# A change to a kernel

A Trainium2 kernel in Tile. Each change is traced through the code before it is run; then its result is given, and at the end why.

## The inputs

From the reference program:

~~~python
D_MODEL = 2048
BATCH = 1
SEQ = 256
DEPTH = 1
CHUNK = 64
Q_BLOCK = 128
EPS = 1e-6
ROPE_THETA = 10000.0
RET_HEADS = 8
RET_QK_DIM = 128
RET_V_DIM = 256
RET_QK_W = RET_HEADS * RET_QK_DIM
RET_V_W = RET_HEADS * RET_V_DIM
MLA_HEADS = 16
Q_LORA = 512
KV_LORA = 512
QK_NOPE = 128
QK_ROPE = 64
V_HEAD = 128
MLA_QK_DIM = QK_NOPE + QK_ROPE
MLA_V_W = MLA_HEADS * V_HEAD
D_FF = 4 * D_MODEL
IN_SPLITS = (RET_QK_W, RET_QK_W, RET_V_W, RET_V_W, Q_LORA, KV_LORA, QK_ROPE, D_MODEL, D_MODEL)
N_IN = sum(IN_SPLITS)
kernel_name = "hybrid_retention_mla_gated_encoder"
_drawn_inputs = setup_inputs
def setup_inputs(seed: int = 0) -> dict:
    key = jax.random.key(seed)
    ks = jax.random.split(key, 20)
    f32 = jnp.float32
    def nrm(k, shape, fan_in):
        return jax.random.normal(k, shape, f32) * (fan_in ** -0.5)
    def gain(k, shape):
        return 1.0 + 0.02 * jax.random.normal(k, shape, f32)
    x = jax.random.normal(ks[0], (BATCH, SEQ, D_MODEL), f32)
    start = jax.random.randint(ks[1], (BATCH, 1), 0, 4096, dtype=jnp.int32)
    positions = (start + jnp.arange(SEQ, dtype=jnp.int32)[None, :]).astype(jnp.int32)
    return {
        "x": x,
        "positions": positions,
        "norm_mix_g": gain(ks[2], (DEPTH, D_MODEL)),
        "w_in": nrm(ks[3], (DEPTH, D_MODEL, N_IN), D_MODEL),
        "ret_norm_g": gain(ks[4], (DEPTH, RET_V_W)),
        "w_ret_o": nrm(ks[5], (DEPTH, RET_V_W, D_MODEL), RET_V_W),
        "q_a_norm_g": gain(ks[6], (DEPTH, Q_LORA)),
        "w_q_b": nrm(ks[7], (DEPTH, Q_LORA, MLA_HEADS * MLA_QK_DIM), Q_LORA),
        "kv_a_norm_g": gain(ks[8], (DEPTH, KV_LORA)),
        "w_kv_b": nrm(ks[9], (DEPTH, KV_LORA, MLA_HEADS * (QK_NOPE + V_HEAD)), KV_LORA),
        "w_mla_o": nrm(ks[10], (DEPTH, MLA_V_W, D_MODEL), MLA_V_W),
        "w_out": nrm(ks[11], (DEPTH, D_MODEL, D_MODEL), D_MODEL),
        "norm_mlp_g": gain(ks[12], (DEPTH, D_MODEL)),
        "w_up": nrm(ks[13], (DEPTH, D_MODEL, D_FF), D_MODEL),
        "w_down": nrm(ks[14], (DEPTH, D_FF, D_MODEL), D_FF),
        "norm_f_g": gain(ks[15], (D_MODEL,)),
    }
def setup_inputs(seed=0):
    import zlib
    import numpy as np
    out = dict(_drawn_inputs(seed))
    spreads = {}
    factors = {'norm_mix_g': 3.887,
     'ret_norm_g': 22.912,
     'q_a_norm_g': 24.533,
     'kv_a_norm_g': 26.908,
     'norm_mlp_g': 12.366,
     'norm_f_g': 20.905}
    for name, (base, spread) in spreads.items():
        noise = np.random.default_rng([zlib.crc32(name.encode()), seed]).standard_normal(out[name].shape)
        drawn = base * np.exp(spread * noise) if base else spread * noise
        out[name] = __import__('jax').numpy.asarray(drawn.astype(out[name].dtype))
    for name, factor in factors.items():
        out[name] = (out[name] * factor).astype(out[name].dtype)
    return out
~~~

## The kernel

This version passes the check below. Parts that the changes do not touch are left out, as marked.

~~~python
import itertools
import math
from contextlib import ExitStack
import numpy as np
import concourse.bass as bass
import concourse.bacc as bacc
import concourse.tile as tile
from concourse import mybir
from concourse._compat import with_exitstack
from concourse.bass_utils import run_bass_kernel_spmd
F32 = mybir.dt.float32
F32R = mybir.dt.float32r
BF16 = mybir.dt.bfloat16
I32 = mybir.dt.int32
AF = mybir.ActivationFunctionType
ALU = mybir.AluOpType
P = 128
S = 256
D = 2048
KT = D // P
LORA = 512
LT = LORA // P
RH = 8
MH = 16
CHUNK = 64
DFF = 8192
FT = DFF // P
SU = 3
SJ = KT // 2
ST = SU * 1024 // P
EARLY, LATE = 6, 2
AHEAD = 4
PAIRED = 6
MAKE = 9, 2 * EARLY + 18
SUMS = (4, 7, 10), (0, 1, 2)
MANUAL = {getattr(mybir.EngineType, n) for n in ('Activation', 'DVE', 'PE', 'SP', 'Pool')}
SSF = 68
DP = FT // 2
KP = KT // 2
XC = 2, 10
EARLIES = 7, 15, 60
SEVEN = {"rg": ((2, 4, 5),), "rv": ((2, 4, 5), (2, 4, 5)), "gr": ((1, 3, 5, 6), (2, 4, 5)), "yr": ((2, 4, 5), (2, 4, 5)), "gm": ((3, 5, 6), (2, 4, 5))}
DS = (3, 6, 8, 11, 13, 16, 18, 20, 22, 24, 26), (3, 5, 7, 9, 11, 13, 15, 17, 19, 21, 23, 25, 27)
# ... lines 44 to 50 stand in the diff
EPS = 1e-6
QK_SCALE = float(192.0 ** -0.5)
LOWEST = -3.4e38
WARM = 8
MASKED = -3.0e38
MAGIC = 12582912.0
INV_2PI = float(np.float32(1.0 / (2.0 * math.pi)))
C1 = 6.25
C2 = 17.0 / 512.0
C3 = float(np.float32(2.0 * math.pi - C1 - C2))
PI_F = 3.1415925
V_MIX, V_RET, V_QA, V_KV, V_MLP, V_INV = 0, 16, 32, 36, 40, 56
N_VEC = 60
FIRSTS = 6
XN = (9, 13)
ANGLES = (0,) * 6 + (2,) * 8 + (0, 0)
FILL = 1, 1, 1, 1, 1, 1, 1, 1
LEAD = S + FIRSTS * P
C_ID, C_MASK = 0, 128
N_CONST = 512
def _consts():
    c = np.zeros((P, N_CONST), np.float32)
    c[:, C_ID : C_ID + P] = np.eye(P)
    p = np.arange(P)
    own = np.where(p[None, :] // CHUNK <= p[:, None] // CHUNK, 0.0, MASKED)
    c[:, C_MASK : C_MASK + 128] = own
    c[:, C_MASK + 256 : C_MASK + 384] = own
    return c
def _rope_cols():
    c = np.zeros((P, 4), np.float32)
    p = np.arange(P)
    inv64 = (10000.0 ** (-np.arange(64, dtype=np.float64) / 64)).astype(np.float32)
    inv32 = (10000.0 ** (-np.arange(32, dtype=np.float64) / 32)).astype(np.float32)
    c[:, 0] = np.tile(inv64, 2)
    c[:, 1] = np.tile(inv32, 4)
    c[:, 2] = np.where(p < 64, 1.0, -1.0)
    c[:, 3] = np.where(p % 64 < 32, 1.0, -1.0)
    return c
def _decay():
    lg = np.log(1.0 - 2.0 ** (-5.0 - np.arange(RH)))[None, :, None, None]
    m = np.arange(P)[:, None, None, None]
    n = np.arange(P)[None, None, None, :]
    diag = np.where(
        n // CHUNK < m // CHUNK, 0.0, np.exp(lg * np.abs(n - m))
    )
    diag = np.where(n // CHUNK > m // CHUNK, np.exp(lg * (n - m)), diag)
    off = np.exp(lg * (n + P - m))
    d = np.concatenate([diag, off], axis=2) * 128.0 ** -0.5
    return np.ascontiguousarray(d.reshape(P, RH, 256).astype(np.float32))
@with_exitstack
def block_kernel(ctx: ExitStack, tc: tile.TileContext, A):
    nc = tc.nc
    V, SC, G, PE = nc.vector, nc.scalar, nc.gpsimd, nc.tensor
    act = ctx.enter_context(tc.tile_pool(name="act", bufs=6))
    wp = ctx.enter_context(tc.tile_pool(name="wp", bufs=3))
    cp = ctx.enter_context(tc.tile_pool(name="cp", bufs=1))
    pmm = ctx.enter_context(tc.tile_pool(name="pmm", bufs=4, space=bass.MemoryType.PSUM))
    pat = ctx.enter_context(tc.tile_pool(name="pat", bufs=4, space=bass.MemoryType.PSUM))
    def big(name, dt=F32, shape=(P, KT, S)):
        return act.tile(list(shape), dt, tag="act16", name=name)
    class Pair:
        def __init__(self, name):
            self.t = [big(f"{name}{i}", F32R, (P, KT // 2, 2, S)) for i in range(2)]
        def both(self, k):
            return self.t[k // 8][:, k % 8].rearrange("p j n -> p (j n)")
        def hi(self, k, sl=slice(None)):
            return self.t[k // 8][:, k % 8, 0, sl]
        def lo(self, k, sl=slice(None)):
            return self.t[k // 8][:, k % 8, 1, sl]
        def span(self, k, n):
            b = self.t[k // 8][:, k % 8 : k % 8 + n]
            return b[:, :, 0], b[:, :, 1]
    class Lora:
        def __init__(self, t):
            self.t = t
        def both(self, k):
            return self.t[:, k].rearrange("p j n -> p (j n)")
        def hi(self, k, sl=slice(None)):
            return self.t[:, k, 0, sl]
        def lo(self, k, sl=slice(None)):
# ... lines 131 to 134 left out
        return pat.tile([P, 512], F32, tag="at", name=name)
# ... lines 136 to 138 left out
        dt, bufs = (F32, 5) if kind == "raw" else (F32R, 4)
        return wp.tile(shape, dt, tag=kind, bufs=bufs, name=f"{kind}{uid[0]}")
    def weights(src, shape, into=None):
        raw = wtile("raw", shape)
# ... lines 143 to 160 left out
    def t_unit(out, src, x):
        ws = [weights(src[:, half * HK : (half + 1) * HK], [P, HK, P]) for half in range(2)]
        for half, w in enumerate(ws):
            t_pass1(out, w, x, half * HK, HK, half == 0)
        for half, w in enumerate(ws):
# ... lines 166 to 175 left out
    def n_unit(outs, src, x, k0, nk, start, stop):
        for kh in range(0, nk, 2):
            w = weights(src[:, kh : kh + 2], [P, 2, 512])
            first, last = start and kh == 0, stop and kh == nk - 2
            for t, out in enumerate(outs):
                n_tile(out, w, x, t, k0 + kh, 2, first, last)
# ... lines 182 to 189 left out
    def combine(pair, j, o, pool=None):
        n = o.shape[1]
        if pool:
            x, q = (
                pool.tile([P, n, 2, 2, P], F32, tag=f"mix{i}", bufs=1, name=f"mix{i}{uid[0]}_{j}") for i in range(2)
# ... lines 195 to 197 left out
            x, q = wtile("raw", [P, n, 2, 2, P]), wtile("raw", [P, n, 4, P])
# ... lines 199 to 212 left out
    class Combos:
# ... lines 214 to 217 left out
        def make(self, c):
            if c % 2 == 0:
                self.t.append(big(f"{self.name}{c // 2}", F32R, (P, KT // 4, 2, 4, P)))
# ... lines 221 to 228 left out
    slot = [0]
    env = {}
    def rings(pool, more, sraw, forms, big=None):
        slot[0] = -1
# ... lines 233 to 246 left out
    class Step:
# ... lines 248 to 253 left out
            self.rb = wtile("raw", [P, 2, 512])
# ... lines 255 to 257 left out
                self.ra = wtile("raw", [P, 2, 512])
# ... lines 259 to 262 left out
        def prep(self, part):
            if part == 0:
                V.tensor_tensor(
                    out=self.fa, in0=self.rb[:, 1:].to_broadcast([P, 2, 512]), in1=self.ra, op=ALU.add
                )
                self.middle()
            r = (self.ra, self.fa, self.fb, self.rb[:, :1])[part]
            hi, lo = pair([P, r.shape[1], 512])
            split(hi, lo, r)
            self.ws[part] = hi, lo
            if part == 0:
                V.tensor_tensor(out=self.fb[:, 0], in0=self.fa[:, 0], in1=self.ra[:, 1], op=ALU.add)
                V.tensor_tensor(out=self.fb[:, 1], in0=self.fb[:, 0], in1=self.rb[:, 0], op=ALU.add)
        def middle(self):
            pass
        def mm(self, part):
# ... lines 279 to 283 left out
            first, last = self.j == 0, self.j == SJ - 1
            for f, i, o in PRODUCTS:
                if i == part:
                    ah, al = self.x.get(f, self.j)
                    q = self.qs[f]
                    PE.matmul(q, ah, hi[:, o], start=first, stop=False)
# ... lines 290 to 294 left out
    class Banks:
# ... lines 296 to 312 left out
    class Tokens:
        def __init__(self, pair, j, sets):
            self.pair, self.j, self.sets = pair, j, sets
# ... lines 316 to 318 left out
        mix = prep = cut = load
# ... lines 320 to 322 left out
        def get(self, f):
            if f in Combos.RAW:
                return self.block(*Combos.RAW[f])
            c = self.sets[self.j]
            return c[:, 0, Combos.FORM[f]], c[:, 1, Combos.FORM[f]]
    class Eight:
        def __init__(self, banks, src, h, into=None):
            self.banks, self.src, self.h, self.into, self.raw, self.ws = banks, src, h, into, {}, {}
        def load(self, part):
            if part == self.h.direct:
                self.h.load()
            self.raw[part] = wtile("raw", [P, 2, 512])
            nc.sync.dma_start(self.raw[part], self.src[:, 1:3] if part else self.src[:, 0::3])
        def prep(self, part):
            if part == 0:
                self.h.prep()
            if self.into:
                if part == 0:
                    self.over = big(f"over{uid[0]}", F32R, (P, 2, 2, 2, 512))
                hi, lo = self.over[:, part, 0], self.over[:, part, 1]
            else:
                hi, lo = pair([P, 2, 512])
            split(hi, lo, self.raw.pop(part))
            self.ws[part] = hi, lo
        def add(self, part, t, c):
            hi, lo = self.ws[part]
            i = c if part else 1 - c
            self.banks.add(ROLE[t, c], self.h.block(part, t), (hi[:, i], lo[:, i]))
        def mm(self, part):
            for t in range(2):
                for c in range(2):
                    self.add(part, t, c)
            self.ws.pop(part)
            self.after(part)
        def after(self, part):
            pass
    class Seven(Step):
        def __init__(self, banks, src, h, n, end=None):
            super().__init__(None, src, None, n, None, end)
            self.banks, self.h = banks, h
        def load(self, part):
            if part == 0:
                self.h.load()
            super().load(part)
        def prep(self, part):
            if part == 0:
                self.h.mix()
                self.h.prep()
            super().prep(part)
        def middle(self):
            self.h.cut()
# ... lines 374 to 385 left out
        banks.rest = {(0, 0): q5, (0, 1): e, (1, 0): f, (1, 1): t3}
# ... lines 387 to 394 left out
    later = []
    def soon(n):
        for entry in list(later):
            entry[0] -= 1
            if entry[0] < 0:
                later.remove(entry)
                entry[1]()
    def stream(parts, after):
        loaded = prepped = 0
        for n, (it, h) in enumerate(parts):
# ... lines 405 to 408 left out
            while prepped < min(len(parts), n + ahead + 1):
                parts[prepped][0].prep(parts[prepped][1])
# ... lines 411 to 414 left out
    def product(parts, name, src, x, sets, tmp, at, done, order):
        count = sum(isinstance(p, Seven) for p, h in parts if h == 0)
        for half in range(len(at)):
            banks = Banks(name, half, KP, len(at[half]))
            def end(banks=banks, half=half):
                sums = partial(banks, tmp)
                late = max(at[half]) > KP - 3
                later.extend([d if late else 2 * d + 1, lambda: next(sums)] for d in range(2))
            def last(part, banks=banks, half=half):
                if part:
                    for t in range(2):
                        for c in range(2):
                            later.append([2 * t + c, lambda t=t, c=c: done(banks, t, c, 2 * half + c)])
            s = list(range(len(sets)))[: len(at[half])]
            n = [j for j in order if j not in s]
            for m in range(KP):
                if m in at[half]:
                    j = s.pop(0)
                    st = Seven(banks, src[half, j], Tokens(x, j, sets), count, end if m == max(at[half]) else None)
                    parts += [(st, h) for h in range(4)]
                    count += 1
                else:
                    j = n.pop(0)
                    st = Eight(banks, src[half, j], Tokens(x, j, sets))
# ... lines 439 to 508 left out
    firsts = [(mmps if j < 4 else atps)(f"first{j}") for j in range(FIRSTS)]
# ... lines 510 to 512 left out
    def angles():
        V.tensor_copy(posf, posi)
        yield
        for j, (ang, kk) in enumerate(turned):
# ... lines 517 to 530 left out
    with tc.manual_schedule(engines=MANUAL):
        rows, turning = [], angles()
        def fetch(k):
            t = lead0[:, N_VEC:] if k == 0 else wtile("raw", [P, LEAD])
            d = N_VEC + k * LEAD
            cuts = {0: (-N_VEC, S, S + 3 * P, LEAD), 1: (0, S + 3 * P, LEAD)}.get(k, (0, LEAD))
            for c0, c1 in zip(cuts, cuts[1:]):
                o = N_VEC if k == 0 else 0
                nc.sync.dma_start((lead0 if k == 0 else t)[:, o + c0 : o + c1], A["lead"][:, d + c0 : d + c1])
            rows.append(t)
# ... lines 541 to 546 left out
        for k in range(KT):
            if k > 1:
                fetch(k)
            if k == 4:
                nc.sync.dma_start(posi, A["positions"].partition_broadcast(P))
            elif k == 10:
                nc.sync.dma_start(con, A["con"])
            if k in XN:
                r = XN.index(k)
                nc.sync.dma_start(xn[:, r], A["x"][r * P : (r + 1) * P])
# ... lines 557 to 572 left out
            for _ in range(ANGLES[k]):
                next(turning, None)
# ... lines 575 to 593 left out
    def table(j):
# ... lines 595 to 605 left out
        tabs.append((cos, sin))
# ... lines 607 to 623 left out
    class Turned:
        def __init__(self, u):
            self.u, self.raw, self.ws = u, {}, {}
        def load(self, part):
            self.raw[part] = wtile("raw", [P, HK, P])
            nc.sync.dma_start(self.raw[part], A["w_rqk"][self.u][:, part * HK : (part + 1) * HK])
        def prep(self, part):
            hi, lo = pair([P, HK, P])
            split(hi, lo, self.raw.pop(part))
            self.ws[part] = hi, lo
        def mm(self, part):
# ... lines 635 to 639 left out
            if part:
# ... lines 641 to 644 left out
                if i:
                    later.append([1, lambda: rope(qk[:, :, h], vals.pop(h), *tabs[0], 64)])
    vals = {}
    rv = big("rv", shape=(P, 2, D))
    def tokens(out, act):
        def done(banks, t, c, col):
            o = out[:, t, col * 512 : (col + 1) * 512]
            V.tensor_tensor(out=o, in0=banks.q[ROLE[t, c]], in1=banks.rest[t, c], op=ALU.add)
            later.append([1, lambda: SC.activation(o, o, act, scale=rx[:, t : t + 1])])
        return done
    def run(parts, after=lambda n: None):
        with tc.manual_schedule(engines=MANUAL):
            stream(parts, after)
            while later:
                soon(0)
    def room(name, more, sraw, big=None):
        ctx = ExitStack()
        pool = ctx.enter_context(tc.tile_pool(name=name, bufs=1))
        tmp = pool.tile([P, 4, 512], F32, name=f"{name}sums")
# ... lines 664 to 666 left out
    sums = big("sumsa", shape=(P, 8, 512))
    tmp = sums[:, :4]
    rings(None, 2, False, sums[:, 4:].rearrange("p (a b) n -> p a b n", a=2), spare)
    xs = [xc[:, i] for i in range(3)]
    parts = [(t, h) for t in map(Turned, range(FIRSTS, 2 * RH)) for h in range(2)]
    product(parts, "rv", A["w_rv"], x, xs, tmp, SEVEN["rv"], tokens(rv, AF.Copy), range(KP))
# ... lines 673 to 675 left out
    def gates(banks, t, c, col):
# ... lines 677 to 680 left out
        later.append([1, lambda: SC.activation(o, o, AF.Silu, scale=rx[:, t : t + 1])])
    product(parts, "rg", A["w_rg_s"], x, xs, tmp, SEVEN["rg"], gates, range(KP))
    making = iter([])
    def after(n):
# ... lines 685 to 692 left out
        next(making, None)
# ... lines 694 to 698 left out
    def n_cols(name, src, x, c, between=()):
        pss = [mmps(f"{name}{c}{t}") for t in range(2)]
        todo = iter(between)
        for kq in range(4):
            n_unit(pss, src[4 * c + kq], x, 4 * kq, 4, kq == 0, kq == 3)
            fn = next(todo, None)
# ... lines 705 to 708 left out
    def lora_norm(s, parts):
# ... lines 710 to 715 left out
        for i, (t, c0, ps) in enumerate(parts):
# ... lines 717 to 745 left out
    def compress():
        for t in range(2):
            pkv.append([mmps(f"kv{t}"), mmps(f"kw{t}")])
        for k in range(0, KT, 2):
            for half in range(2):
                w = weights(A["w_ckv"][k // 2, half], [P, 2, 288])
# ... lines 752 to 761 left out
    def queries():
        pcq.extend(atps(f"cq{t}") for t in range(2))
        for k in range(0, KT, 2):
            w = weights(A["w_cq"][k // 2], [P, 2, 512])
# ... lines 766 to 770 left out
            else:
                next(making, None)
# ... lines 773 to 782 left out
    if True:
        preps, sds, ons = {}, {}, {}
        def ret_gates():
            for g in range(2, RH // 2):
                pss = [mmps(f"rg{g}{t}") for t in range(2)]
                for kq in range(4):
                    for kh in range(2):
                        src = A["w_rg"][4 * g - 8 + kq][:, 2 * kh : 2 * kh + 2]
# ... lines 791 to 797 left out
        def ret_prep(h):
# ... lines 799 to 806 left out
            nc.sync.dma_start(dec, A["dec"][:, h])
# ... lines 808 to 829 left out
            on = rp.tile([P, 2, S], F32, tag="on", bufs=3, name=f"on{h}")
# ... lines 831 to 860 left out
        for h in range(RH):
            next(gates, None)
# ... lines 863 to 867 left out
            for _ in range(FILL[h]):
                next(gates, None)
            ret_values(h)
        next(kvs)
        next(kvs)
        ret_out(RH - 2)
        next(kvs)
        next(kvs)
# ... lines 876 to 878 left out
    for _ in range(4):
        next(kvs)
# ... lines 881 to 894 left out
    xs.append(xd[:, 0])
    parts = product([], "gr", A["w_gret"], x, xs, tmp, SEVEN["gr"], tokens(m1, AF.Sigmoid), range(KP))
    def after(n):
# ... lines 898 to 904 left out
        if n >= gm_at + 1:
            next(turning, None)
    product(parts, "yr", A["w_ret_o"], ry, [yc[:, i] for i in range(yc.shape[1])], tmp, SEVEN["yr"], gated, range(KP))
    gm_at = len(parts)
    gm = cc = None
    product(
        parts, "gm", A["w_gmla"], x, xs, tmp, SEVEN["gm"], lambda *a: tokens(gm, AF.Sigmoid)(*a), range(KP)
# ... lines 912 to 917 left out
    with ExitStack() as mctx:
# ... lines 919 to 927 left out
        for j, b in enumerate(sides):
# ... lines 929 to 931 left out
        for j, b in enumerate(sides):
# ... lines 933 to 936 left out
        def mla_scores(h):
# ... lines 938 to 949 left out
            for j, sl in enumerate(parts):
# ... lines 951 to 954 left out
            for j, sl in enumerate(parts):
# ... lines 956 to 960 left out
            for j, sl in enumerate(parts):
# ... lines 962 to 987 left out
        def mla_projections(g):
            j0 = 2 * (g % 2)
            raw = rope_pool.tile([P, 2, S], F32, tag="val", bufs=2, name=f"raw{g}")
            for i, ps in lora_pair(A["w_qpe"][g // 2, :, j0 : j0 + 2], cq, g == 0):
                join(raw[:, i], ps)
                if i:
# ... lines 994 to 996 left out
                    for j, b in enumerate(sides):
# ... lines 998 to 1007 left out
            for jj in range(2):
                js = slice(2 * jj, 2 * jj + 2)
                qh = []
                for i, ps in lora_pair(A["w_qn"][g, :, js], cq, g == jj == 0):
# ... lines 1012 to 1016 left out
                    qh.append((q0[:, :P], qs))
                    yield
                for i, ps in lora_pair(A["w_kn"][g, :, js], ckv, g == jj == 0):
# ... lines 1020 to 1027 left out
            for kh in range(2):
                n_unit(pss, A["w_v"][g, :, 2 * kh : 2 * kh + 2], ckv, 2 * kh, 2, kh == 0, kh == 1)
# ... lines 1030 to 1036 left out
        mob = [Banks("mo", half, KP, n) for half, n in enumerate((0, 4))]
        def mla_out_begin():
            rings(None, 0, False, None)
            todo = itertools.chain(*(combine(my, 2 * i, msets[:, 2 * i : 2 * i + 2]) for i in range(2)))
            for j in range(6):
                d = Eight(mob[0], A["w_mla_o"][0, j], Tokens(my, j, None))
                for part in range(2):
                    d.load(part)
                    d.prep(part)
                    d.mm(part)
                    if 2 * j + part >= MADE:
                        next(todo, None)
# ... lines 1049 to 1055 left out
        def mla_attention(g):
            plan = {}
            slots = SLOTS[g == 3]
            for fn, when in zip((mla_scores, mla_turn, mla_values), slots):
                for i in range(4):
                    plan.setdefault(when[i], []).append((fn, 4 * g + i))
# ... lines 1062 to 1065 left out
        def interleave(a, b):
            for _ in a:
                next(b, None)
# ... lines 1069 to 1084 left out
    def mlp_turn(c, jj, d, ps=atps):
        kt = 4 * c + 2 * jj
        pT = transposed(f"ht{c}{jj}", hn, kt, ps)
        def cut():
            for j in range(2):
                g = vec[:, V_MLP + kt + j : V_MLP + kt + j + 1]
                split(hT.hi(kt + j), hT.lo(kt + j), pT[:, j * S : (j + 1) * S], scale=g)
        later.append([d, cut])
    def merge_turn(c, jj, ps):
        kt = 4 * c + 2 * jj
        pT = transposed(f"mt{c}{jj}", gm, kt, ps)
        later.append([1, lambda: split(*mg.span(kt, 2), pT.rearrange("p (j n) -> p j n", j=2))])
# ... lines 1097 to 1107 left out
    def at(n, fn):
        plan.setdefault(n, []).append(fn)
# ... lines 1110 to 1121 left out
    def summed(c, t, ps):
        h = entry(c, t)
        V.tensor_tensor(out=h, in0=ps, in1=h, op=ALU.add)
        later.append([0, lambda: SC.activation(ps, h, AF.Square, accum_out=ssh[:, t, c : c + 1])])
    class Chunk:
        def __init__(self, c, m, outs):
            self.c, self.m, self.outs = c, m, outs
        def load(self, part):
            self.raw = wtile("raw", [P, 2, 512])
            k = self.m % 2 * 2
            nc.sync.dma_start(self.raw, A["w_out"][4 * self.c + self.m // 2][:, k : k + 2])
        def prep(self, part):
            self.w = pair([P, 2, 512])
            split(*self.w, self.raw)
        def mm(self, part):
            c, m, outs = self.c, self.m, self.outs
            if m == 0:
                outs.extend(atps(f"wo{c}{t}") for t in range(2))
            for t in range(2):
                n_tile(outs[t], self.w, mg, t, 2 * m, 2, m == 0, m == 7)
            if m == 7:
                later.extend([t * (c == 0), lambda t=t: summed(c, t, outs[t])] for t in range(2))
    def over(banks):
        def fn(part):
            if part:
                for i, (t, c) in enumerate(((0, 0), (1, 0), (0, 1), (1, 1))):
                    later.append([i, lambda t=t, c=c: merged(banks, t, c)])
        return fn
    def in_pairs(banks, src, x, seq, used, then, over):
        count, steps = sum(k == 7 for k, _ in seq), 0
        for k, j in seq:
            h = Tokens(x, j, used)
            if k == 7:
                steps += 1
                def end():
                    sums = partial(banks, wsums)
                    later.extend([d, lambda: next(sums)] for d in range(2))
                    then()
                it = Seven(banks, src[j], h, steps - 1, end if steps == count else None)
                parts.extend((it, part) for part in range(4))
            else:
                it = Eight(banks, src[j], h)
                parts.extend((it, part) for part in range(2))
        if over:
            it.after = over
    def mo_half(half, seq):
        used = [msets[:, i] for i in range(4)]
        in_pairs(mob[half], A["w_mla_o"][half], my, seq, used, lambda: None, over(mob[half]))
# ... lines 1170 to 1175 left out
    def chunks(c):
        outs = []
        parts.extend((Chunk(c, m, outs), 0) for m in range(8))
# ... lines 1179 to 1182 left out
    def raised():
# ... lines 1184 to 1187 left out
        later.extend([2 + t, lambda t=t: fn(t)] for t in range(2))
    def ended(part):
        if part:
            for i, (c, t) in enumerate(((0, 0), (0, 1), (1, 0), (1, 1))):
                later.append([i, lambda t=t, c=c: summed(2 + c, t, wob.q[ROLE[t, c]])])
    seq = [(7 if j in FINAL else 8, j) for j in FORDER]
    used = {j: wsets[:, i] for i, j in enumerate(FINAL)}
    def final(seq, then):
        return in_pairs(wob, A["w_out_s"], mg, seq, used, raised, then)
# ... lines 1197 to 1200 left out
    at(base + 1, lambda: nc.sync.dma_start(hn, A["x"].rearrange("(t p) d -> p t d", p=P)))
    for i in range(4):
        at(base + 3 + i, lambda i=i: merge_turn(2 + i // 2, i % 2, atps))
    at(base + FSETS, lambda: makings.append(combine(mg, FINAL[0], wsets[:, :2])))
    for jj in range(2):
        at(mid + 9, lambda jj=jj: mlp_turn(0, jj, jj + 1))
    at(base + MAKE0, lambda: makings.append(hc.make(0)))
# ... lines 1208 to 1213 left out
    at(off + 2, lambda: makings.append(hc.make(1)))
# ... lines 1215 to 1220 left out
    hid = [
        hidd.tile([P, 2, S], F32, name=f"hid{i}") if i in WHOLE else hidd.tile([P, 2, 2, S], F32, name=f"hid{i}")
# ... lines 1223 to 1225 left out
    def store(pair, t):
        if pair in WHOLE:
# ... lines 1228 to 1234 left out
        later.append([1, rest])
# ... lines 1236 to 1243 left out
    class Unit:
        def __init__(self, i, order, between=None):
            self.i, self.order, self.between, self.raw, self.ws = i, order, between, {}, {}
        def load(self, part):
            self.raw[part] = wtile("raw", [P, HK, P])
            k = (part ^ self.order) * HK
            nc.sync.dma_start(self.raw[part], A["w_up"][self.i][:, k : k + HK])
        def prep(self, part):
            hi, lo = pair([P, HK, P])
            split(hi, lo, self.raw.pop(part))
            self.ws[part] = hi, lo
# ... lines 1255 to 1265 left out
        def evict(self):
# ... lines 1267 to 1272 left out
            V.tensor_tensor(out=u[:, n], in0=t[:, 0], in1=t[:, 1], op=ALU.add)
            def rest():
                for f in (AF.Relu, AF.Square):
                    SC.activation(u[:, n : n + 1], u[:, n : n + 1], f)
                if n:
                    store(pair, open_pairs.pop(pair))
            later.append([2, rest])
    turns = []
    def turn(u, jj):
        pT = atps(f"zt{u}{jj}")
        for j in range(2):
            kt = 2 * jj + j
            for t in range(2):
                o = j * S + t * P
                src = zo[:, 0, 2 * t + kt // 4, kt % 4 * P : kt % 4 * P + P]
                PE.transpose(pT[:, o : o + P], src, ident)
        square(4 * u + jj, pT)
    def step(u, j, qs):
        def end():
            sums = s_end(qs, zo[:, 0].rearrange("p (t c) n -> p t c n", t=2), zo[:, 1])
            next(sums)
            later.extend([d, lambda: next(sums)] for d in SUMS[u == SU - 1])
            turns.extend(lambda jj=jj: turn(u, jj) for jj in range(4))
        def between():
            if turns and j:
                turns.pop(0)()
        return Step(qs, A["w_up_s"][u, j], hc, j, between, end)
    def drain(n):
        def fn(part):
            for _ in range(n[part]):
                turns.pop(0)()
        return fn
    early = [Unit(i, 1) for i in range(EARLY)]
    parts += [(e, h) for h in range(2) for e in early]
    units = list(range(EARLY, FT - ST - LATE))
    slots = [(u, j, h) for u in range(SU) for j in range(SJ) for h in (1, 3)][:-1]
    whole = [t for t in slots if t[2] == 3]
    room = len(units) - len(whole)
    halves = [t for t in slots if t[2] == 1]
    if room >= 0:
        use = set(whole) | {halves[i * len(halves) // room] for i in range(room)}
    else:
        use = {t for t in whole if t[1] != PAIRED or t[0] >= -room}
    for u in range(SU):
        qs = {}
        for j in range(SJ):
            st = step(u, j, qs)
            for h in range(4):
                parts.append((st, h))
                if (u, j, h) in use:
                    un = Unit(units.pop(0), 0)
                    parts += [(un, 0), (un, 1)]
    assert not units
    for n, i in enumerate(range(FT - ST - LATE, FT - ST)):
        un = Unit(i, 0, drain(((0, 1), (1, 2))[n]))
        parts += [(un, 0), (un, 1)]
    down = len(parts)
    combs, sets = {}, {}
    ssf = cp.tile([P, 2, SSF], F32, name="ssf")
    rf = cp.tile([P, 2], F32, name="rf")
    class Hidden:
        def __init__(self, j):
            self.j = j
            self.direct = j not in WHOLE
        def load(self):
            if self.direct:
                self.t = hp.tile([P, 2, 2, S], F32R, tag="dd", bufs=5, name=f"dd{uid[0]}")
                nc.sync.dma_start(self.t.bitcast(F32), hid[self.j])
            else:
                self.raw = held(f"hl{uid[0]}")
                nc.sync.dma_start(self.raw, hid[self.j])
        def prep(self):
            if not self.direct:
                self.t = hp.tile([P, 2, 2, S], F32R, tag="ds", bufs=2, name=f"ds{uid[0]}")
                split(self.t[:, 0], self.t[:, 1], self.raw)
        def mix(self):
            self.q = None
            if self.j not in sets:
                if self.direct:
                    self.raw = held(f"hl{uid[0]}")
# ... lines 1353 to 1360 stand in the diff
                r = self.raw.rearrange("p k (t n) -> p (k t) n", t=2)
                V.tensor_tensor(
                    out=q[:, :2], in0=r[:, :1].to_broadcast([P, 2, P]), in1=r[:, 1:3], op=ALU.subtract
                )
                V.tensor_tensor(out=q[:, 2], in0=q[:, 1], in1=r[:, 1], op=ALU.subtract)
                V.tensor_tensor(out=q[:, 3], in0=q[:, 2], in1=r[:, 3], op=ALU.add)
        def cut(self):
            if self.q is not None:
                split(sets[self.j][:, 0], sets[self.j][:, 1], self.q)
        def block(self, k, t):
            ts = slice(t * P, (t + 1) * P)
            return self.t[:, 0, k, ts], self.t[:, 1, k, ts]
        def get(self, f):
            if f in Combos.RAW:
                return self.block(*Combos.RAW[f])
# ... lines 1376 to 1381 stand in the diff
        def narrow(self, t, c):
            last = mmps("dnlast")
            for q, cs in ((self.banks.q[ROLE[t, c]], slice(0, 256)), (last, slice(256, 512))):
                own = q is last
                for part, (hi, lo) in self.ws.items():
                    i = c if part else 1 - c
                    ah, al = self.h.block(part, t)
                    q = q[:, :256]
                    PE.matmul(q, ah, hi[:, i, cs], start=own and part == 0, stop=False)
                    PE.matmul(q, ah, lo[:, i, cs], start=False, stop=False)
                    PE.matmul(q, al, hi[:, i, cs], start=False, stop=part == 1)
            return last
    def residual(half, t, c):
        o = (2 * half + c) * 512
        return hn2[:, t, o : o + 512]
    def fold(half, t, c, p):
        h = residual(half, t, c)
        V.scalar_tensor_tensor(h, in0=p, scalar=rh2[:, t : t + 1], in1=h, op0=ALU.mult, op1=ALU.add)
    def finish(half, t, c, n, lo=0, hi=512):
        h = residual(half, t, c)[:, lo:hi]
        ps = both[half].q[ROLE[t, c]][:, lo:hi]
        V.scalar_tensor_tensor(h, in0=ps, scalar=rh2[:, t : t + 1], in1=h, op0=ALU.mult, op1=ALU.add)
        def square():
            o = gt[:, 1, c * 512 + lo : c * 512 + hi] if half else ps
            SC.activation(o, h, AF.Square, accum_out=ssf[:, t, n : n + 1])
        return square
    def scale(t, c):
        h = residual(0, t, c)
        V.tensor_tensor(out=h, in0=h, in1=gt[:, 0, c * 512 : (c + 1) * 512], op=ALU.mult)
    def placed(seven, at):
        s, n = list(seven), [j for j in (*range(ST // 2, DP), *range(ST // 2)) if j not in seven]
        return [(s if m in at else n).pop(0) for m in range(DP)]
    def sums(t, n):
        r = rf[:, t : t + 1]
        if n == 2:
            V.reduce_sum(r, ssf[:, t, :3], axis=mybir.AxisListType.X)
            V.tensor_scalar(r, r, 1.0 / D, EPS, op0=ALU.mult, op1=ALU.add)
            return
        V.scalar_tensor_tensor(r, in0=ssf[:, t, n : n + 1], scalar=1.0 / D, in1=r, op0=ALU.mult, op1=ALU.add)
        if n == 4:
            G.tensor_tensor(out=r, in0=r, in1=negh[:, :1], op=ALU.pow)
    def normalize(t, lo, hi, eng=nc.sync):
        r = rf[:, t : t + 1]
        o = hn2[:, t, lo:hi]
        if lo < 1024:
            SC.activation(o, o, AF.Copy, scale=r)
        else:
# ... lines 1429 to 1439 stand in the diff
        def end(banks=banks):
            sums = partial(banks, gt[:, 1].rearrange("p (i n) -> p i n", i=4))
# ... lines 1442 to 1449 stand in the diff
            elif half and m == 1:
                hooks[len(parts)] = len(FETCH)
            if m in at:
                st = Seven(banks, A["w_down"][half, j], Hidden(j), count, end if m == max(at) else None)
                parts += [(st, h) for h in range(4)]
                count += 1
            elif half and m >= DP - KEPT:
# ... lines 1457 to 1463 stand in the diff
        for fn in plan.pop(n, ()):
            fn()
        if makings and (n < off + 2 * EARLY or n % 2 == 0):
            if next(makings[0], makings) is makings:
                makings.pop(0)
        if n == off - 1:
            wctx.close()
            zd = zctx.enter_context(tc.tile_pool(name="zd", bufs=1))
            env["forms"] = big("forms", shape=(P, 4, 2, 512))
        if n == down - 8:
            zctx.close()
            hp = ctx.enter_context(tc.tile_pool(name="hp", bufs=1))
        if n == off + 3:
            keep = hidd.tile([P, 2, D], F32, name="hnkeep")
            SC.dma_start(keep, hn)
            zo = big("zo", shape=(P, 2, 4, 512))
        elif n - off in MAKE:
            makings.append(hc.make(2 + MAKE.index(n - off)))
        at = hooks.get(n, -1)
        if at == 0:
            hn2 = big("hn2", shape=(P, 2, D))
            gt = big("gt", shape=(P, 2, D))
        if 0 <= at < 4:
            t, part = at % 2, slice(at // 2 * 1024, at // 2 * 1024 + 1024)
            nc.sync.dma_start(hn2[:, t, part], keep[:, t, part])
        elif at == 4:
            nc.sync.dma_start(gt[:, 0], A["norm_f_g"].partition_broadcast(P))
        elif at == len(FETCH):
            for t in range(2):
                for c in range(2):
                    def one(t=t, c=c):
                        later.append([1, finish(0, t, c, c)])
                    later.append([2 * t + c, one])
                    later.append([6 + 2 * t + c, lambda t=t, c=c: scale(t, c)])
    zo = keep = hn2 = gt = hp = zd = None
    rings(zp, MORE, True, wforms)
    with tc.manual_schedule(engines=MANUAL):
        stream(parts, after)
        assert not later
        for t in range(2):
            for c in range(2):
                for d in kept:
                    if (t, c) == (1, 1) and d is kept[-1]:
                        tail = d.narrow(t, c)
                        continue
                    for part in range(2):
                        d.add(part, t, c)
                if c == 0:
                    finish(1, t, 0, 2)()
                    if t:
                        for i in range(2):
                            normalize(0, 512 * i + 1024, 512 * i + 1536)
                            normalize(0, 512 * i, 512 * i + 512)
                    sums(t, 2)
                else:
                    square = finish(1, t, 1, 3, 0, 256)
                    square()
                    square = finish(1, t, 1, 4, 256, 512)
                    if t:
                        h = residual(1, 1, 1)[:, 256:]
                        V.scalar_tensor_tensor(
                            h, in0=tail[:, :256], scalar=rh2[:, 1:], in1=h, op0=ALU.mult, op1=ALU.add
                        )
                    square()
                    sums(t, 3)
                    sums(t, 4)
        for lo, hi in ((1024, 1280), (0, 256), (1280, 2048), (256, 1024)):
            normalize(1, lo, hi, SC if lo < 1024 else nc.sync)
def _t_units(w):
    k, n = w.shape
    return np.ascontiguousarray(w.reshape(k // P, P, n // P, P).transpose(2, 1, 0, 3))
def _n_units(w):
    k, n = w.shape
    u = w.reshape(k // 512, 4, P, n // 512, 512).transpose(3, 0, 2, 1, 4)
    return np.ascontiguousarray(u.reshape(-1, P, 4, 512))
def _s_steps(w):
    k, n = w.shape
    b = w.reshape(k // 256, 2, P, n // 1024, 2, 512)
    q = np.stack([b[:, 0, :, :, 1], b[:, 1, :, :, 0], b[:, 1, :, :, 1], b[:, 0, :, :, 0]], axis=3)
    return np.ascontiguousarray(q.transpose(2, 0, 1, 3, 4))
def _cols(v):
    return np.asarray(v).reshape(-1, P).T
def kernel(x, positions, norm_mix_g, w_in, ret_norm_g, w_ret_o, q_a_norm_g, w_q_b,
           kv_a_norm_g, w_kv_b, w_mla_o, w_out, norm_mlp_g, w_up, w_down, norm_f_g):
# ... lines 1548 to 1560 left out
    ins = {
# ... lines 1562 to 1586 left out
        "w_down": _s_steps(np.asarray(w_down)[0]),
# ... lines 1588 to 1590 left out
    A = {
        n: nc.dram_tensor(n, a.shape, mybir.dt.from_np(a.dtype), kind="ExternalInput").ap()
        for n, a in ins.items()
    }
    A["out"] = nc.dram_tensor("out", (S, D), F32, kind="ExternalOutput").ap()
    with tile.TileContext(nc, schedule_with_timeline_sim=True) as tc:
        block_kernel(tc, A)
    res = run_bass_kernel_spmd(nc, [ins], core_ids=[0])
    return np.asarray(res.results[0]["out"]).reshape(1, S, D)
~~~

## The check

Each version is built for the chip and then run in the instruction-level simulator with its race detector on. The run must end, and the outputs must be finite and agree with the reference within bounds. A version can fail by a data race, a semaphore race, a deadlock, NaN or inf, wrong values, a read of memory that it has not written, or a refusal by the build. The simulator fills memory that was never written with NaN and refuses most reads of bytes that still belong to an earlier tile. Tile gives a tile its slot at its first write; tiles of one tag take their slots in the order in which the code first writes them, while other ready work may be reordered; a deadlock over slots is found when the kernel is built.

## Change 1, to the kernel above

~~~diff
--- before.py
+++ after.py
@@ -44,7 +44,8 @@
 MADE, MERGE, MORDER = 5, 1, ((8, 4), (8, 5), (7, 0), (8, 6), (7, 1), (7, 2), (7, 3), (8, 7))
 FINAL, FORDER, FSETS, HEAD, MAKE0 = (4, 5), (0, 1, 2, 3, 6, 4, 5, 7), 8, 3, 35
 WHOLE = (14, 17, 20, 23, 26, 30, 31, 8, 9, 10, 11)
-EVERY = 3
+BORDER = (29,)
+ENDS = ((1, 5), (3, 7)), ((1, 5), (3, 7))
 FETCH = 3, 6, 10, 13, 16
 KEPT = 3
 MORE = 3
@@ -1353,8 +1354,8 @@
                     V.tensor_tensor(
                         out=self.raw, in0=self.t[:, 0].bitcast(F32), in1=self.t[:, 1].bitcast(F32), op=ALU.add
                     )
-                n = len(sets) % len(WHOLE)
-                if len(sets) < len(WHOLE) and n % 4 == 0:
+                n = len(sets) % 12
+                if len(sets) < 12 and n % 4 == 0:
                     combs[n // 4] = big(f"comb{n // 4}", F32R, (P, 4, 2, 4, P))
                 sets[self.j] = combs[n // 4][:, n % 4]
                 self.q = q = held(f"dq{uid[0]}").rearrange("p k (t n) -> p (k t) n", t=2)
@@ -1376,6 +1377,13 @@
             i = {5: 0, 2: 1, 6: 2, 4: 3}[f]
             c = sets[self.j]
             return c[:, 0, i], c[:, 1, i]
+    class Sets(Eight):
+        def prep(self, part):
+            super().prep(part)
+            if part == 0:
+                self.h.mix()
+            else:
+                self.h.cut()
     class Kept(Eight):
         def mm(self, part):
             pass
@@ -1429,11 +1437,12 @@
             V.scalar_tensor_tensor(o, in0=o, scalar=r, in1=gt[:, 0, lo:hi], op0=ALU.mult, op1=ALU.mult)
         eng.dma_start(A["out"][t * P : (t + 1) * P, lo:hi], o)
     both = [Banks("dn", half, DP, len(at)) for half, at in enumerate(DS)]
-    extra = [j for j in range(DP) if j not in WHOLE][: len(DS[1]) - len(WHOLE)]
-    again = list(WHOLE)
-    for i, j in enumerate(extra):
-        again.insert(EVERY * (i + 1) - 1, j)
-    orders = placed(WHOLE, DS[0]), placed(again, DS[1])
+    first = placed(WHOLE, DS[0])
+    extra = [first[m] for m in BORDER]
+    again = [*WHOLE, *extra]
+    for i, j in enumerate([j for j in first if j not in again][: len(DS[1]) - len(again)]):
+        again.insert(3 * i + 2, j)
+    orders = first, placed(again, DS[1])
     hooks, kept, count = {}, [], 0
     for half, banks in enumerate(both):
         at = DS[half]
@@ -1442,8 +1451,9 @@
             def spread(t):
                 for c in range(2):
                     fold(banks.half, t, c, banks.rest[t, c])
-            later.extend([2 * d + 1, lambda: next(sums)] for d in range(2))
-            later.extend([2 * d + 5, lambda d=d: spread(d)] for d in range(2))
+            for (n, m), d in zip(ENDS[banks.half], range(2)):
+                later.append([n, lambda: next(sums)])
+                later.append([m, lambda d=d: spread(d)])
         for m, j in enumerate(orders[half]):
             if half == 0 and m in FETCH:
                 hooks[len(parts)] = FETCH.index(m)
@@ -1457,7 +1467,7 @@
                 kept.append(Kept(banks, A["w_down"][half, j], Hidden(j), m != DP - 2))
                 parts += [(kept[-1], h) for h in range(2)]
             else:
-                d = Eight(banks, A["w_down"][half, j], Hidden(j))
+                d = (Eight if half or m not in BORDER else Sets)(banks, A["w_down"][half, j], Hidden(j))
                 parts += [(d, h) for h in range(2)]
     def after(n):
         nonlocal zo, keep, hn2, gt, hp, zd
~~~

### Trace

**Step 1. Hunks in order.**
- Constants: `EVERY` goes; `BORDER = (29,)` and `ENDS` come.
- `Hidden.mix`: the set index is now modulo 12, with bound 12 instead of `len(WHOLE)`. It touches `combs` (tag `act16`) and `sets`.
- New class `Sets(Eight)`: `mix` in `prep(0)` and `cut` in `prep(1)`. It touches the `held` tiles, the `dd` tile and one comb quarter.
- Orders: `extra` is taken from `first[29]`, and one more block is inserted at index 2.
- `end`: the same four `later` entries, with counts now from `ENDS`.
- The Eight built in half 0 at position 29 becomes `Sets`.

**Step 2. The orders by hand.** `ST = 3 * 1024 // 128 = 24`, `DP = 32`, and `WHOLE` has 11 entries.
- `DS[0]` has 11 positions and `DS[1]` has 13 (3, 5, …, 27).
- In `placed`, the non-seven list is 12, 13, 15, 16, 18, 19, 21, 22, 24, 25, 27, 28, 29, then 0 to 7: 21 blocks.
- So `first` starts 12, 13, 15, 14, 16, 18, 17 and ends at positions 26 to 31 with 11, 2, 3, 4→28, 5→29, 6→30, 7→31. That listing has a slip: position 25 is 2, 26 is 11, 27 is 3, 28 is 4, 29 is 5, 30 is 6 and 31 is 7.
- Thus `extra = [5]`, and `again` has 12 entries. The slice takes `13 - 12 = 1` block, the first of `first` not in `again`, which is 12. Inserted at index 2, it gives 14, 17, 12, 20, 23, 26, 30, 31, 8, 9, 10, 11, 5.
- That is 13 entries for 13 positions. Half 1's other 19 blocks are 13, 15, …, 29, 0 to 4, 6, 7. All 32 blocks occur once in each half, so no product is lost or doubled.

**Step 3. Set slots.** Is every comb quarter written before it is read, and is none overwritten early?
- Half 0 sevens give `len(sets)` 0 to 10, with `big(...)` at 0, 4 and 8. Block 5 at position 29 follows position 26 in prep order, so `len(sets)` is 11. The test `n % 4 == 0` fails for 11, and `combs[2][:, 3]` is used. That quarter had no earlier owner.
- In half 1, blocks 14 and 17 are already in `sets`. Block 12 finds length 12: `n = 0`, the bound test fails, and it takes `combs[0][:, 0]`, block 14's quarter. Block 14's last read is in its Seven at position 3.
- With parts counted from position 3 as p, block 14 multiplies at p to p+3 and block 12's first part is p+12 (4 + 2 + 4 + 2). The overwrite is traced before block 14's last multiplication only with a prep lead of at least 9 parts.
- The line setting `ahead` is left out. `pair` tiles rotate over 4 buffers plus `MORE = 3` rings, and the old block 0 took quarter 0 at this same position 7. The distance is therefore unchanged by the edit; with the write traced after the reads, Tile orders it behind them.
- The last seven, block 5 at position 27, reads `sets[5]`, written in half 0. Its new `Hidden` sets `self.q = None`, so `cut` does nothing.

**Step 4. `Sets` reading `self.t`.** Block 5 is not in `WHOLE`, so `direct` is True. `Eight.load` has `if part == self.h.direct: self.h.load()`, so `dd` is created at `load(1)`, while `mix` runs in `prep(0)`. Is `self.t` there in time?
- It must be bound when `prep(0)` of this part is traced, which needs the load cursor at least one part beyond the prep cursor. The load loop in `stream` is left out.
- The loop keeps separate `loaded` and `prepped` counters, and raw weights have 5 buffers, which leave room for loads leading preps. A lead of one part suffices.
- Once traced, the DMA into `dd` precedes the V add as a tracked write, and Tile gives the wait. No printed line contradicts the lead, so this remains the riskiest spot.

**Step 5. Can that wait close a cycle?** V now waits in `prep(0)` for the `dd` load.
- On the SP queue, ahead of that load stand raw loads up to `Sets` part 0. Their slots are released by splits of earlier parts, all traced before `mix`.
- The `dd` tag has 5 buffers; the direct blocks are at positions 21, 23, 25, 27, 28, 29, so the load at 29 waits for position 21's multiplications, many parts back. Nothing earlier depends on `mix`.

**Step 6. `dd` at the end of half 1.** Position 27 used to be block 11, not direct; now it is block 5.
- Direct positions end 26, 27, 28, 29, 30, 31, and the last three are `Kept`, held to the tail. Tile 31 reuses position 26's slot, freed when that Eight has multiplied. Five live tiles in five slots fit, and position 26 needs none of the later loads.

**Step 7. `held` tiles.** `mix` for a direct block takes two `held` tiles: `raw` and `dq`.
- The size of that tag is left out. Now `dq` lives from `prep(0)` to `prep(1)`, which are adjacent parts. The next whole Seven, block 14, starts 12 parts after `Sets` part 0 (2 + 2 + 2 + 6).
- Even if its load fell in between, that load would at most wait for `cut`, whose input (`dq`) does not come from it. No cycle follows.

**Step 8. Operands and shapes.** `raw = hi + lo` reads `t[:, 0]` and `t[:, 1]`, both SBUF from partition 0, so the quadrant hang described in the Trainium skill for two SBUF inputs cannot arise. `q` has four forms, and `split(sets[..][:, 0], sets[..][:, 1], self.q)` fills both parts of the [2, 4, P] quarter.

**Step 9. `act16` tiles.** Three combs as before, with `hn2` and `gt`. The `over` tiles come late: comb 0's last user is block 23 at index 4 and comb 1's is block 8 at index 8, both earlier than in the old order. No additional slot is asked for.

**Step 10. `end`.** Old entries had counts 1, 3 for `next(sums)` and 5, 7 for `spread`; new pairs (1, 5) and (3, 7) give the same counts. Only list order changes, and distinct counts fire in distinct calls of `soon`. `n` and `m` are local to `end`, so the outer `m` is untouched, and `d=d` binds.

**Step 11. Class choice.** `Eight if half or m not in BORDER else Sets` yields `Sets` only in half 0. Position 29 of half 1 meets `m >= DP - KEPT` first and stays `Kept`. `Sets.mm` is `Eight.mm`, so the PSUM groups and the seven counts 11 and 13 given to `Banks` are unchanged.

**Step 12. Weighing.** No printed line yields a fault. The riskiest access is `mix` reading `self.t` in `prep(0)`; the traced DMA in `h.load()` orders it, given loads that lead preps by one part. The reused quarter is safe by the 12-part distance. The forecast is a pass.

Verdict before the run: it passes the check (chance of passing: 84 in 100).

### Result

The version passed the check.

## Why change 1 passed

A near version deadlocked:

~~~text
DeadlockException: Deadlock detected!
Tile comb3_12951 (needed by I-12978, InstTensorCopy from kernel.py::473) is waiting for a slot of tag 'act16' of pool 'act' (bufs=6); all of that tag's slots are held by comb0_11704, comb1_12177, comb2_12590, forms_8267, gt_11801, hn2_11800.
Tile raw1344_13054 (needed by I-13055, InstDMACopy from kernel.py::336) is waiting for a slot of tag 'raw' of pool 'wp' (bufs=5); all of that tag's slots are held by raw1331_12943, raw1334_12972, raw1337_12992, raw1340_13014, raw1343_13032.
If the tiles on a line above must be live at the same time, raise bufs= for their tag or give some of them another tag.
[cut]
~~~

From that version to this one:

~~~diff
--- before.py
+++ after.py
@@ -45,5 +45,5 @@
 FINAL, FORDER, FSETS, HEAD, MAKE0 = (4, 5), (0, 1, 2, 3, 6, 4, 5, 7), 8, 3, 35
 WHOLE = (14, 17, 20, 23, 26, 30, 31, 8, 9, 10, 11)
-BORDER = (29, 30)
+BORDER = (29,)
 ENDS = ((1, 5), (3, 7)), ((1, 5), (3, 7))
 FETCH = 3, 6, 10, 13, 16
@@ -1355,6 +1355,6 @@
                         out=self.raw, in0=self.t[:, 0].bitcast(F32), in1=self.t[:, 1].bitcast(F32), op=ALU.add
                     )
-                n = len(sets)
-                if n % 4 == 0:
+                n = len(sets) % 12
+                if len(sets) < 12 and n % 4 == 0:
                     combs[n // 4] = big(f"comb{n // 4}", F32R, (P, 4, 2, 4, P))
                 sets[self.j] = combs[n // 4][:, n % 4]
@@ -1440,5 +1440,8 @@
     first = placed(WHOLE, DS[0])
     extra = [first[m] for m in BORDER]
-    orders = first, placed([*WHOLE, *extra], DS[1])
+    again = [*WHOLE, *extra]
+    for i, j in enumerate([j for j in first if j not in again][: len(DS[1]) - len(again)]):
+        again.insert(3 * i + 2, j)
+    orders = first, placed(again, DS[1])
     hooks, kept, count = {}, [], 0
     for half, banks in enumerate(both):
~~~

The place most easily broken is the supply of set tiles. Half 1 takes 13 sets (`DS[1]` has 13 positions), and three comb tiles hold 12. The message shows all six `act16` slots taken: `comb0`, `comb1`, `comb2`, `forms`, `gt`, `hn2`.

In the near version `BORDER = (29, 30)` made the 12th and 13th sets in half 0. At the 13th, `n = len(sets)` is 12 and `n % 4 == 0` calls `big` for `comb3`. Half 1 still has to read the other combs, so no slot comes free; the message names exactly this wait, and the `raw` line is likely its consequence.

Here position 29 alone adds block 5, as set 11, in the unused quarter `combs[2][:, 3]`. `again` puts block 12 at index 2, position 7 of half 1. There `n = len(sets) % 12` is 0 and `len(sets) < 12` is false, so block 12 takes block 14's quarter instead of a new tile. Block 14 multiplies at position 3, with 12 parts between the two starts.

The wrap alone would not do: with `BORDER = (29, 30)`, block 6 would overwrite block 14's forms before half 1 read them (not run). The earlier kernel wrapped with `% len(WHOLE)`. The rule, more live tiles of a tag than `bufs`, comes from the code and the message.

On a chip. No chip run of this version is shown, and a pass in the simulator leaves that open.

The trace in hindsight. The forecast was right. Step 3 decided it: "the bound test fails, and it takes `combs[0][:, 0]`". Step 9 agrees, "No additional slot is asked for", though it never adds up the six slots and leaves out `forms`.

Step 5 is false in one place: "the direct blocks are at positions 21, 23, 25, 27, 28, 29". Half 0 has 21 direct positions; these are the six that end at 29, and the direct positions 30 and 31 come after them. Its use, the load at 29 reusing position 21's slot, recounts correctly.

Steps 3, 4 and 7 rested partly on left-out lines: `ahead`, the load loop of `stream` and the `held` tag. The pass settles, for the check only, that the load of `dd` precedes `mix` and that no slot cycle exists.

To carry over. When a change lets one more cached set outlive the phase that makes it, count the tiles of its tag against `bufs`. If the index wraps, check that the quarter's former owner has had its last read before the new write.
